# A change to a kernel

A Trainium2 kernel in Tile. Each change is traced through the code before it is run; then its result is given, and at the end why.

## The inputs

From the reference program:

~~~python
D_MODEL = 2048
BATCH = 1
SEQ = 256
DEPTH = 1
GLA_HEADS = 4
GLA_KEY_DIM = D_MODEL // 2
GLA_VALUE_DIM = D_MODEL
GLA_HEAD_K = GLA_KEY_DIM // GLA_HEADS
GLA_HEAD_V = GLA_VALUE_DIM // GLA_HEADS
GK_RANK = 16
GATE_LOGIT_NORMALIZER = 16.0
CHUNK = 64
CONV_WIDTH = D_MODEL
CONV_K = 3
FFN_HIDDEN = ((8 * D_MODEL + 3 * 256 - 1) // (3 * 256)) * 256
EPS = 1e-6
IN_SPLITS = [
    GLA_KEY_DIM,
    GLA_KEY_DIM,
    GLA_VALUE_DIM,
    GLA_VALUE_DIM,
    GK_RANK,
    CONV_WIDTH,
    CONV_WIDTH,
    CONV_WIDTH,
    D_MODEL,
    D_MODEL,
]
IN_COLS = int(sum(IN_SPLITS))
SPLIT_IDX = [int(i) for i in np.cumsum(IN_SPLITS)[:-1]]
kernel_name = "hybrid_gla_shortconv_gated_merge"
_drawn_inputs = setup_inputs
def setup_inputs(seed: int = 0) -> dict:
    key = jax.random.key(seed)
    ks = jax.random.split(key, 12)
    f32 = jnp.float32
    nrm = lambda k, shape, scale: jax.random.normal(k, shape, f32) * scale
    return {
        "x": nrm(ks[0], (BATCH, SEQ, D_MODEL), 1.0),
        "mix_norm_w": 1.0 + nrm(ks[1], (DEPTH, D_MODEL), 0.02),
        "w_in": nrm(ks[2], (DEPTH, D_MODEL, IN_COLS), D_MODEL ** -0.5),
        "w_gk_up": nrm(ks[3], (DEPTH, GK_RANK, GLA_KEY_DIM), GK_RANK ** -0.5),
        "b_gk_up": nrm(ks[4], (DEPTH, GLA_KEY_DIM), 0.1),
        "gla_norm_w": 1.0 + nrm(ks[5], (DEPTH, GLA_HEAD_V), 0.02),
        "conv_w": nrm(ks[6], (DEPTH, CONV_K, CONV_WIDTH), CONV_K ** -0.5),
        "w_out": nrm(ks[7], (DEPTH, D_MODEL, D_MODEL), D_MODEL ** -0.5),
        "ffn_norm_w": 1.0 + nrm(ks[8], (DEPTH, D_MODEL), 0.02),
        "w_gate_up": nrm(ks[9], (DEPTH, D_MODEL, 2 * FFN_HIDDEN), D_MODEL ** -0.5),
        "w_down": nrm(ks[10], (DEPTH, FFN_HIDDEN, D_MODEL), FFN_HIDDEN ** -0.5),
        "final_norm_w": 1.0 + nrm(ks[11], (D_MODEL,), 0.02),
    }
def setup_inputs(seed=0):
    import zlib
    import numpy as np
    out = dict(_drawn_inputs(seed))
    spreads = {}
    factors = {'b_gk_up': 4.433, 'gla_norm_w': 8.0, 'ffn_norm_w': 4.424, 'final_norm_w': 2.909}
    for name, (base, spread) in spreads.items():
        noise = np.random.default_rng([zlib.crc32(name.encode()), seed]).standard_normal(out[name].shape)
        drawn = base * np.exp(spread * noise) if base else spread * noise
        out[name] = __import__('jax').numpy.asarray(drawn.astype(out[name].dtype))
    for name, factor in factors.items():
        out[name] = (out[name] * factor).astype(out[name].dtype)
    return out
~~~

## The kernel

This version passes the check below. Parts that the changes do not touch are left out, as marked.

~~~python
from contextlib import ExitStack
import concourse.bass as bass
import concourse.tile as tile
from concourse import mybir
from concourse._compat import with_exitstack
from concourse.masks import make_identity
F32 = mybir.dt.float32
F32R = mybir.dt.float32r
I8 = mybir.dt.int8
AF = mybir.ActivationFunctionType
ALU = mybir.AluOpType
AX = mybir.AxisListType
P = 128
T = 256
NT = T // P
D = 2048
KC = D // P
H = 4
DK = 256
DV = 512
C = 64
NCH = T // C
# ... lines 23 to 26 left out
PIECE = 1024
# ... lines 28 to 31 left out
GK0 = 6144
GB0 = 6160
GC0 = 8208
XC0 = 10256
MA0 = 12304
MB0 = 14352
def plan():
    groups = []
    def w_in(key, c0, n):
        groups.append((key, "w_in", 0, KC, c0, n))
    for i in range(H):
        w_in(f"k{i}", K0 + i * 256, 256)
        w_in(f"q{i}", Q0 + i * 256, 256)
        w_in(f"v{i}", V0 + i * 512, 512)
    for i in range(4):
        for name, c0 in (("gc", GC0), ("xc", XC0), ("gb", GB0), ("g", G0), ("ma", MA0), ("mb", MB0)):
# ... lines 48 to 65 stand in the diff
        n = PIECE // w
# ... lines 67 to 112 stand in the diff
        count["tick"] += 1
        due = [p for p in pending if p[0] <= count["tick"]]
# ... lines 115 to 120 stand in the diff
        return ready.pop((key, k0))
    def used(n=1):
        count["used"] += n
        for _ in range(n):
            tick()
    def mm3(ps, sh, sl, mh, ml, first, last):
        nc.tensor.matmul(ps, lhsT=sh, rhs=ml, start=first, stop=False)
        nc.tensor.matmul(ps, lhsT=sl, rhs=mh, start=False, stop=False)
        nc.tensor.matmul(ps, lhsT=sh, rhs=mh, start=False, stop=last)
    def tok_piece(ps, t, piece, k0, nk, ah, al):
        hi, lo, n = piece
        ts = slice(t * P, (t + 1) * P)
        for k in range(n):
# ... lines 134 to 140 stand in the diff
                tok_piece(ps[t], t, piece, k0, nk, ah, al)
            used()
        return ps
    def col_piece(ps, piece, k0, ah, al):
        hi, lo, n = piece
        for k in range(n):
            kk = k0 + k
            for m in range(2):
# ... lines 149 to 155 stand in the diff
                if each and key == keys[0]:
                    each(k0)
                used()
# ... lines 159 to 176 stand in the diff
    xh = aT.tile([P, KC, T], F32R, tag="ah", name="xh")
    xl = aT.tile([P, KC, T], F32R, tag="al", name="xl")
    def start(xs, a, b):
        nc.sync.dma_start(xs[:, 0:b - a, :], xt[:, a * T:b * T].rearrange("p (k t) -> p k t", t=T))
        if a == 0:
            nc.sync.dma_start(cols, cols_in)
        for j in range(b - a):
            k = a + j
            nc.scalar.activation(xh[:, k, :], xs[:, j, :], AF.Copy, scale=mixc[:, k:k + 1])
            nc.vector.scalar_tensor_tensor(out=xl[:, k, :], in0=xs[:, j, :], scalar=mixc[:, k:k + 1],
                                           in1=xh[:, k, :].bitcast(F32), op0=ALU.mult, op1=ALU.subtract)
    def split_gkw():
        nc.sync.dma_start(gkr, gkw_in.rearrange("p (k r) -> p k r", r=RANK))
        nc.scalar.copy(gw[:, :, 0:RANK], gkr)
        nc.vector.tensor_tensor(out=gw[:, :, RANK:2 * RANK], in0=gkr, in1=gw[:, :, 0:RANK].bitcast(F32),
                                op=ALU.subtract)
    h = res.tile([P, NT, D], F32, name="h")
    xv = x.rearrange("(t p) d -> p t d", p=P)
    xs0 = wraw.tile([P, 4, T], F32, tag="raw", name="xs")
    hooks[(0, 0)] = lambda: start(xs0, 0, 2)
    hooks[(0, 2)] = lambda: start(xs0[:, 2:4, :], 2, 4)
    hooks[(1, 0)] = split_gkw
    for q in range(1, 4):
        hooks[(2 * q, 0)] = lambda q=q: start(wraw.tile([P, 4, T], F32, tag="raw", name="xs"), 4 * q, 4 * q + 4)
    def square_sum(src, acc):
        junk = junk_pool.tile([P, 512], F32, tag="junk", name="junk")
        nc.scalar.activation(junk[:, :src.shape[-1]], src, AF.Square, accum_out=acc)
# ... lines 204 to 229 stand in the diff
            nc.tensor.matmul(gk_ps, lhsT=gw[:, k, :], rhs=xh[:, k, :], start=False, stop=k == KC - 1)
    ident = const.tile([P, P], F32, name="ident")
# ... lines 232 to 243 stand in the diff
    gks = gpool.tile([96, T], F32R, tag="gks", name="gks")
    def load_h(j):
        nc.sync.dma_start(h[:, :, j * 512:(j + 1) * 512], xv[:, :, j * 512:(j + 1) * 512])
    def load_rest():
        nc.sync.dma_start(gku, gku_in)
        nc.sync.dma_start(gnb, gnw.to_broadcast([P, DV]))
    def make_constants():
# ... lines 251 to 257 stand in the diff
            nc.vector.tensor_copy(mask[:, t, :], maskf)
        nc.gpsimd.memset(restart, 1.0)
        nc.gpsimd.memset(restart.rearrange("p (n c) -> p n c", c=C)[:, :, 0:1], 0.0)
    def x_squares(j):
        for t in range(NT):
            square_sum(h[:, t, j * 512:(j + 1) * 512], ssx4[:, t, j:j + 1])
    def x_rstd():
# ... lines 265 to 271 stand in the diff
            nc.tensor.matmul(rb_ps[:, t * P:(t + 1) * P], lhsT=spread, rhs=ident, start=True, stop=True)
        nc.vector.tensor_copy(rb, rb_ps)
    def split_up():
        nc.scalar.copy(gus, gku)
        nc.vector.tensor_tensor(out=gus[64:96, :], in0=gku[64:96, :], in1=gus[64:96, :].bitcast(F32),
                                op=ALU.subtract)
    later(3, make_constants)
    for j in range(4):
        later(H_AT[j], lambda j=j: load_h(j))
        later(SQ_AT[j], lambda j=j: x_squares(j))
    later(6, load_rest)
    later(9, split_up)
    later(11, x_rstd)
    later(12, spread_rstd)
    first = mm_cols(["k0", "q0"], xh, xl, gk_chunks)
    def split_low():
        nc.vector.tensor_tensor(out=gkl, in0=gk_ps[0:32, :], in1=rb[0:32, :], op=ALU.mult)
        nc.scalar.copy(gks[0:32, :], gkl)
        nc.vector.tensor_tensor(out=gks[32:64, :], in0=gkl, in1=gks[0:32, :].bitcast(F32), op=ALU.subtract)
        nc.scalar.copy(gks[64:96, :], gkl)
# ... lines 292 to 298 stand in the diff
            m = m0 + j
            nc.scalar.activation(za[:, m, :], zp[:, j, :], AF.Abs, bias=bgk[:, m:m + 1])
            nc.vector.tensor_scalar(out=zm[:, m, :], in0=zp[:, j, :], scalar1=bgk[:, m:m + 1], scalar2=0.0,
                                    op0=ALU.add, op1=ALU.min)
    bc = gpool.tile([P, NM, T], F32, tag="bc", name="bc")
    eq = gpool.tile([P, NM, T], F32, tag="eq", name="eq")
    ek = gpool.tile([P, NM, T], F32, tag="ek", name="ek")
    exk = gpool.tile([P, NM, P], F32, tag="exk", name="exk")
    exq = gpool.tile([P, NM, P], F32, tag="exq", name="exq")
    inv = 1.0 / 16.0
    def ch(n):
        return bc[:, :, n * C:(n + 1) * C]
    def last(n):
        return bc[:, :, (n + 1) * C - 1:(n + 1) * C].to_broadcast([P, NM, C])
    def log_decay():
        nc.scalar.activation(za, za, AF.Ln)
        nc.vector.tensor_tensor(out=zm, in0=zm, in1=za, op=ALU.add)
    def sum_decay(m0):
        for m in range(m0, m0 + 4):
            nc.vector.tensor_tensor_scan(out=bc[:, m, :], data0=restart, data1=zm[:, m, :],
                                         initial=0.0, op0=ALU.mult, op1=ALU.add)
    def tables_within():
        for n in (0, 2):
            nc.vector.tensor_tensor(out=eq[:, :, n * C:(n + 1) * C], in0=ch(n), in1=last(n), op=ALU.subtract)
            nc.vector.tensor_copy(eq[:, :, (n + 1) * C:(n + 2) * C], ch(n + 1))
        nc.scalar.activation(ek, eq, AF.Exp, scale=-inv)
    def tables_across():
        nc.gpsimd.tensor_tensor(out=exk[:, :, 0:C], in0=last(0), in1=ch(0), op=ALU.subtract)
        nc.gpsimd.tensor_tensor(out=exk[:, :, 0:C], in0=exk[:, :, 0:C], in1=last(1), op=ALU.add)
        nc.gpsimd.tensor_tensor(out=exk[:, :, C:P], in0=last(1), in1=ch(1), op=ALU.subtract)
        nc.gpsimd.tensor_copy(exq[:, :, 0:C], ch(2))
        nc.gpsimd.tensor_tensor(out=exq[:, :, C:P], in0=ch(3), in1=last(2), op=ALU.add)
        nc.scalar.activation(exk, exk, AF.Exp, scale=inv)
        nc.scalar.activation(exq, exq, AF.Exp, scale=inv)
    def at(tick, fn):
        later(tick - count["tick"], fn)
    at(13, split_low)
    for i in range(4):
        at(14 + i // 2, lambda i=i: decay_logits(2 * i))
    at(17, lambda: nc.scalar.activation(za, za, AF.Sigmoid))
    at(19, log_decay)
    at(20, lambda: sum_decay(0))
    at(21, lambda: sum_decay(4))
    at(22, tables_within)
    at(23, lambda: nc.scalar.activation(eq, eq, AF.Exp, scale=inv))
    at(25, tables_across)
    def decayed(i, kr, qr):
        ms = slice(2 * i, 2 * i + 2)
        for e, r in ((eq, qr), (ek, kr), (exq, qr[:, :, P:T]), (exk, kr[:, :, 0:P])):
# ... lines 348 to 354 stand in the diff
            for j, m in enumerate(ms):
                nc.tensor.matmul(ps[:, t, :], lhsT=ek[:, m, ts], rhs=eq[:, m, ts], start=j == 0, stop=j == 1)
        for j, m in enumerate(ms):
            nc.tensor.matmul(ps[:, 2, :], lhsT=exk[:, m, :], rhs=exq[:, m, :], start=j == 0, stop=j == 1)
        raw = gpool.tile([P, 3, P], F32, tag="scr", name="scr")
        nc.gpsimd.memset(raw[:, 0:2, :], 0.0)
        nc.vector.copy_predicated(out=raw[:, 0:2, :], mask=mask, data=ps[:, 0:2, :])
        nc.scalar.copy(raw[:, 2, :], ps[:, 2, :])
        sh = gpool.tile([P, 3, P], F32R, tag="sch", name="sch", bufs=2)
        nc.scalar.copy(sh, raw)
# ... lines 365 to 376 stand in the diff
        for t in range(NT):
            nc.scalar.copy(o[:, t, hs], ps[t])
            square_sum(o[:, t, hs], sso[:, t, i:i + 1])
    for i in range(H):
        kps, qps = first if i == 0 else mm_cols([f"k{i}"], xh, xl) + mm_cols([f"q{i}"], xh, xl)
        kr = gpool.tile([P, 2, T], F32, tag="kr", name="kr", bufs=2)
        qr = gpool.tile([P, 2, T], F32, tag="qr", name="qr", bufs=2)
        def scale_rows(kps=kps, qps=qps, kr=kr, qr=qr):
            for j in range(2):
                nc.vector.tensor_tensor(out=kr[:, j, :], in0=kps[j], in1=rb, op=ALU.mult)
                nc.vector.scalar_tensor_tensor(out=qr[:, j, :], in0=qps[j], scalar=DK ** -0.5, in1=rb,
                                               op0=ALU.mult, op1=ALU.mult)
        if i == 0:
            at(13, scale_rows)
        else:
            scale_rows()
        now = count["tick"]
        at(max(now + 1, 27 + i), lambda i=i, kr=kr, qr=qr: decayed(i, kr, qr))
        at(max(now + 3, 29 + i), lambda i=i: scores(i))
        vps = mm_tok(f"v{i}", KC, 512, xh, xl)
        vh = gpool.tile([P, NT, DV], F32R, tag="vh", name="vh")
        vl = gpool.tile([P, NT, DV], F32R, tag="vl", name="vl")
        for t in range(NT):
            nc.scalar.activation(vh[:, t, :], vps[t], AF.Copy, scale=r1[:, t:t + 1])
            nc.vector.scalar_tensor_tensor(out=vl[:, t, :], in0=vps[t], scalar=r1[:, t:t + 1],
                                           in1=vh[:, t, :].bitcast(F32), op0=ALU.mult, op1=ALU.subtract)
        at(max(count["tick"] + 1, 31), lambda i=i, vh=vh, vl=vl: attend(i, vh, vl))
    ro = const.tile([P, NT, H], F32, name="ro")
    later(3, lambda: rstd_of(sso, DV, ro))
    mh = ml = ew = None
    def conv(i, u, cv):
        cs = slice(i * 512, (i + 1) * 512)
        taps = ew.tile([P, 3, 512], F32, tag="taps", name="taps")
        nc.scalar.dma_start(taps, conv_w[:, :, cs].to_broadcast([P, 3, 512]))
        u1 = ew.tile([P, NT, 512], F32, tag="u1", name="u1")
        u2 = ew.tile([P, NT, 512], F32, tag="u2", name="u2")
        nc.gpsimd.memset(u1[0:1, 0, :], 0.0)
        nc.gpsimd.memset(u2[0:2, 0, :], 0.0)
        nc.scalar.dma_start(u1[1:113, :, :], u[0:112, :, :])
        nc.scalar.dma_start(u1[113:128, :, :], u[112:127, :, :])
        nc.scalar.dma_start(u1[0:1, 1, :], u[127:128, 0, :])
        nc.scalar.dma_start(u2[2:114, :, :], u[0:112, :, :])
        nc.scalar.dma_start(u2[114:128, :, :], u[112:126, :, :])
        nc.scalar.dma_start(u2[0:2, 1, :], u[126:128, 0, :])
        def taps_of(j):
            return taps[:, j:j + 1, :].to_broadcast([P, NT, 512])
        nc.vector.tensor_tensor(out=u2, in0=u2, in1=taps_of(0), op=ALU.mult)
        nc.vector.tensor_tensor(out=u1, in0=u1, in1=taps_of(1), op=ALU.mult)
        nc.vector.tensor_tensor(out=u1, in0=u1, in1=u2, op=ALU.add)
        nc.vector.tensor_tensor(out=cv, in0=u, in1=taps_of(2), op=ALU.mult)
        nc.vector.tensor_tensor(out=cv, in0=cv, in1=u1, op=ALU.add)
    for i in range(4):
        cs = slice(i * 512, (i + 1) * 512)
# ... lines 430 to 438 stand in the diff
        xc = mm_tok(f"xc{i}", KC, 512, xh, xl)
        for t in range(NT):
            nc.vector.scalar_tensor_tensor(out=u[:, t, :], in0=xc[t], scalar=r1[:, t:t + 1], in1=u[:, t, :],
                                           op0=ALU.mult, op1=ALU.mult)
        yb = ew.tile([P, NT, 512], F32, tag="yb", name="yb")
        later(1, lambda i=i, u=u, yb=yb: conv(i, u, yb))
        gb = mm_tok(f"gb{i}", KC, 512, xh, xl)
        for t in range(NT):
            nc.vector.scalar_tensor_tensor(out=yb[:, t, :], in0=gb[t], scalar=r1[:, t:t + 1], in1=yb[:, t, :],
                                           op0=ALU.mult, op1=ALU.mult)
        g = mm_tok(f"g{i}", KC, 512, xh, xl)
        ya = ew.tile([P, NT, 512], F32, tag="ya", name="ya")
        on = ew.tile([P, NT, 512], F32, tag="u2", name="on")
        for t in range(NT):
            nc.scalar.activation(ya[:, t, :], g[t], AF.Sigmoid, scale=r1[:, t:t + 1])
            nc.vector.scalar_tensor_tensor(out=ya[:, t, :], in0=g[t], scalar=r1[:, t:t + 1], in1=ya[:, t, :],
                                           op0=ALU.mult, op1=ALU.mult)
            nc.vector.scalar_tensor_tensor(out=on[:, t, :], in0=o[:, t, cs], scalar=ro[:, t, i:i + 1], in1=gnb,
                                           op0=ALU.mult, op1=ALU.mult)
        nc.vector.tensor_tensor(out=ya, in0=ya, in1=on, op=ALU.mult)
        ma = mm_tok(f"ma{i}", KC, 512, xh, xl)
        for t in range(NT):
            nc.scalar.activation(on[:, t, :], ma[t], AF.Sigmoid, scale=r1[:, t:t + 1])
        nc.vector.tensor_tensor(out=ya, in0=ya, in1=on, op=ALU.mult)
        mb = mm_tok(f"mb{i}", KC, 512, xh, xl)
        sb = ew.tile([P, NT, 512], F32, tag="u1", name="sb")
        for t in range(NT):
            nc.scalar.activation(sb[:, t, :], mb[t], AF.Sigmoid, scale=r1[:, t:t + 1])
            nc.vector.tensor_tensor(out=sb[:, t, :], in0=sb[:, t, :], in1=yb[:, t, :], op=ALU.mult)
            nc.vector.tensor_tensor(out=sb[:, t, :], in0=sb[:, t, :], in1=ya[:, t, :], op=ALU.add)
            later(2, lambda i=i, t=t, sb=sb: transpose_block(sb[:, t, :], t, mh, ml, 4 * i))
# ... lines 470 to 502 stand in the diff
        nc.scalar.dma_start(ov[:, t, 512:1024], h[:, t, 512:1024])
        nc.vector.scalar_tensor_tensor(out=h[:, t, c0:], in0=h[:, t, c0:], scalar=r3, in1=finb[:, c0:],
# ... lines 505 to 556 stand in the diff
_OUTS = [((256, 2048), "float32")]
def _layout(inputs):
    import numpy as np
    f = {k: np.asarray(v)[0] for k, v in inputs.items() if k != "final_norm_w"}
    x = np.ascontiguousarray(f["x"])
    arrays = {
        "x": x,
        "xt": x.T.reshape(KC, P, T).transpose(1, 0, 2).reshape(P, KC * T),
        "cols": np.concatenate(
            [f["mix_norm_w"].reshape(KC, P).T, f["b_gk_up"].reshape(NM, P).T, f["ffn_norm_w"].reshape(KC, P).T], axis=1
        ),
        "gkw": f["w_in"][:, GK0:GK0 + RANK].reshape(KC, P, RANK).transpose(1, 0, 2).reshape(P, KC * RANK),
        "gku": np.concatenate([f["w_gk_up"]] * 6, axis=0),
        "gnw": f["gla_norm_w"].reshape(1, DV),
        "conv_w": f["conv_w"].reshape(1, 3, D),
        "finw": np.asarray(inputs["final_norm_w"]).reshape(1, D),
    }
    sources = {"w_in": f["w_in"], "w_out": f["w_out"], "w_gu": f["w_gate_up"], "w_dn": f["w_down"]}
    pieces = piece_list()
    for mat, w in sources.items():
        mine = [p for p in pieces if p[1] == mat]
        packed = np.empty((len(mine), P, PIECE), w.dtype)
        for j, (_, _, r0, _, n, c0, width) in enumerate(mine):
            block = w[r0:r0 + n * P, c0:c0 + width].reshape(n, P, width).transpose(1, 0, 2)
            packed[j] = block.reshape(P, PIECE)
        arrays[mat] = packed
    return {k: np.ascontiguousarray(a) for k, a in arrays.items()}
def kernel(**inputs):
# ... lines 585 to 591 left out
    for name, a in _layout(inputs).items():
        arrays[f"in_{name}_dram"] = a
        args.append(nc.dram_tensor(f"in_{name}_dram", a.shape, _mybir.dt.from_np(a.dtype), kind="ExternalInput").ap())
    for i, (shape, dtype) in enumerate(_OUTS):
        dt = _mybir.dt.from_np(_np.dtype(dtype))
        args.append(nc.dram_tensor(f"out_{i}_dram", shape, dt, kind="ExternalOutput").ap())
# ... lines 598 to 601 left out
~~~

## The check

Each version is built for the chip and then run in the instruction-level simulator with its race detector on. The run must end, and the outputs must be finite and agree with the reference within bounds. A version can fail by a data race, a semaphore race, a deadlock, NaN or inf, wrong values, a read of memory that it has not written, or a refusal by the build. The simulator fills memory that was never written with NaN and refuses most reads of bytes that still belong to an earlier tile. Tile gives a tile its slot at its first write; tiles of one tag take their slots in the order in which the code first writes them, while other ready work may be reordered; a deadlock over slots is found when the kernel is built.

## Change 1, to the kernel above

~~~diff
--- before.py
+++ after.py
@@ -48,18 +48,17 @@
             w_in(f"{name}{i}", c0 + i * 512, 512)
     for n in range(4):
         groups.append((f"wo{n}", "w_out", 0, KC, n * 512, 512))
-    for half, (f0, f1) in enumerate(HALVES):
+    for p, (f0, f1) in enumerate(PARTS):
         for f in range(f0, f1):
             groups.append((f"fg{f}", "w_gu", 0, KC, f * 512, 512))
             groups.append((f"fu{f}", "w_gu", 0, KC, FF + f * 512, 512))
-        for n, (c0, w) in enumerate(DOWN[half]):
-            groups.append((f"dn{half}_{n}", "w_dn", f0 * 512, (f1 - f0) * 4, c0, w))
+        for n, (c0, w) in enumerate(DOWN[p]):
+            groups.append((f"dn{p}_{n}", "w_dn", f0 * 512, (f1 - f0) * 4, c0, w))
     return groups
-HALVES = ((0, 6), (6, 11))
-DOWN = (
-    ((0, 512), (512, 512), (1024, 512), (1536, 512)),
-    ((0, 512), (512, 512), (1024, 512), (1536, 256), (1792, 256)),
-)
+PARTS = ((0, 4), (4, 8), (8, 11))
+WHOLE = ((0, 512), (512, 512), (1024, 512), (1536, 512))
+DOWN = (WHOLE, WHOLE, ((0, 512), (512, 512), (1024, 512), (1536, 256), (1792, 256)))
+SEVEN = (0, 2, 4, 6, 8, 10)
 def piece_list():
     out = []
     for key, mat, r0, nk, c0, w in plan():
@@ -67,46 +66,113 @@
         out.append([(key, mat, r0 + k * P, k, min(n, nk - k), c0, w) for k in range(0, nk, n)])
     first = [p for pair in zip(out[0], out[1]) for p in pair]
     return first + [p for g in out[2:] for p in g]
+def seven_list(f):
+    sums = [(f"s{f}", (what, q)) for q in range(4) for what in ("11", "t1", "t3", "t2", "t4")]
+    return sums + [(f"s{f}", (what, q)) for q in range(4) for what in ("21", "22")]
+def eight_list(f):
+    return [(f"{m}{f}", k) for m in ("fg", "fu") for k in range(0, KC, 2)]
+def merged(part):
+    f0, f1 = PARTS[part]
+    sevens = [e for f in range(f0, f1) if f in SEVEN for e in seven_list(f)]
+    eights = [e for f in range(f0, f1) if f not in SEVEN for e in eight_list(f)]
+    total, at = 0, []
+    for e in sevens:
+        total += 2 if e[1][0][0] == "t" else 1
+        at.append(total)
+    places = [(a / total, 0, n, e) for n, (a, e) in enumerate(zip(at, sevens))] if sevens else []
+    places += [((n + 0.9) / len(eights), 1, n, e) for n, e in enumerate(eights)]
+    return [e for _, _, _, e in sorted(places)]
+def stream_list():
+    pieces = [(p[0], p[3]) for p in piece_list()]
+    out = [e for e in pieces if e[0][:2] not in ("fg", "fu", "dn")]
+    for part in range(len(PARTS)):
+        out += merged(part)
+        out += [e for e in pieces if e[0].startswith(f"dn{part}_")]
+    return out
 @with_exitstack
 def block_kernel(ctx, tc, x, xt, cols_in, gkw_in, gku_in, gnw, conv_w, finw, w_in, w_out, w_gu, w_dn, out):
     nc = tc.nc
     mats = {"w_in": w_in, "w_out": w_out, "w_gu": w_gu, "w_dn": w_dn}
     const = ctx.enter_context(tc.tile_pool(name="const", bufs=1))
     res = ctx.enter_context(tc.tile_pool(name="res", bufs=1))
-    wraw = ctx.enter_context(tc.tile_pool(name="wraw", bufs=6))
-    whi = ctx.enter_context(tc.tile_pool(name="whi", bufs=6))
-    wlo = ctx.enter_context(tc.tile_pool(name="wlo", bufs=6))
+    wraw = ctx.enter_context(tc.tile_pool(name="wraw", bufs=5))
+    whi = ctx.enter_context(tc.tile_pool(name="whi", bufs=5))
+    wlo = ctx.enter_context(tc.tile_pool(name="wlo", bufs=5))
     junk_pool = ctx.enter_context(tc.tile_pool(name="junk", bufs=1))
     small = ctx.enter_context(tc.tile_pool(name="small", bufs=2))
     aT = ctx.enter_context(tc.tile_pool(name="aT", bufs=1))
-    pmm = ctx.enter_context(tc.tile_pool(name="pmm", bufs=6, space=bass.MemoryType.PSUM))
-    pax = ctx.enter_context(tc.tile_pool(name="pax", bufs=2, space=bass.MemoryType.PSUM))
-    LOOK = 5
-    stream = piece_list()
-    at_matrix = {}
+    psum = ctx.enter_context(tc.tile_pool(name="psum", bufs=1, space=bass.MemoryType.PSUM))
+    turn = {"b": 0, "ax": 0}
+    def bank(shape, name, tag=None):
+        if tag is None:
+            tag = f"b{turn['b'] % 6}"
+            turn["b"] += 1
+        return psum.tile(shape, F32, tag=tag, name=name)
+    def aux(shape, name):
+        turn["ax"] += 1
+        return bank(shape, name, f"ax{turn['ax'] % 2}")
+    LOOK = 4
+    stream = stream_list()
+    index, rows = {}, {}
+    for key, mat, _, k0, n, _, w in piece_list():
+        index[(key, k0)] = (mat, rows.get(mat, 0), n, w)
+        rows[mat] = rows.get(mat, 0) + 1
     ready = {}
     hooks = {}
     count = {"loaded": 0, "used": 0, "tick": 0}
     pending = []
+    held = {}
+    def fetch(key, k0, pool=wraw, tag="raw"):
+        mat, j, n, w = index[(key, k0)]
+        raw = pool.tile([P, n, w], F32, tag=tag, name=tag)
+        nc.sync.dma_start(raw, mats[mat][j].rearrange("p (k c) -> p k c", c=w))
+        return raw
+    def split_tiles(n, w):
+        return (whi.tile([P, n, w], F32R, tag="hi", name="hi"), wlo.tile([P, n, w], F32R, tag="lo", name="lo"), n)
+    def split(raw, piece, a=0, b=None):
+        hi, lo, n = piece
+        ks = slice(a, b or n)
+        nc.scalar.copy(hi[:, ks, :], raw[:, ks, :])
+        nc.vector.tensor_tensor(out=lo[:, ks, :], in0=raw[:, ks, :], in1=hi[:, ks, :].bitcast(F32), op=ALU.subtract)
+    def sum_of(key, what, q):
+        fg, fu = key.replace("s", "fg"), key.replace("s", "fu")
+        if what == "21":
+            return fetch(fg, 4 * q + 2)
+        if what == "22":
+            return fetch(fu, 4 * q + 2)
+        if what == "11":
+            held["y"] = fetch(fg, 4 * q, dpool, "y")
+            return held["y"]
+        y = held["y"]
+        if what == "t1":
+            held["x"] = fetch(fu, 4 * q, dpool, "x")
+            raw = wraw.tile([P, 2, 512], F32, tag="raw", name="raw")
+            nc.vector.tensor_tensor(out=raw, in0=y, in1=held["x"], op=ALU.add)
+            return raw
+        other = y if what == "t2" else fetch(fu if what == "t3" else fg, 4 * q + 2)
+        x = held["x"]
+        nc.vector.tensor_tensor(out=x, in0=x, in1=other, op=ALU.add)
+        return x
     def load_piece():
         i = count["loaded"]
         count["loaded"] += 1
-        key, mat, _, k0, n, _, w = stream[i]
-        j = at_matrix.get(mat, 0)
-        at_matrix[mat] = j + 1
-        raw = wraw.tile([P, n, w], F32, tag="raw", name="raw")
-        hi = whi.tile([P, n, w], F32R, tag="hi", name="hi")
-        lo = wlo.tile([P, n, w], F32R, tag="lo", name="lo")
-        step = n // 2 if i == 0 else n
-        for a in range(0, n, step):
-            b = a + step
-            if (i, a) in hooks:
-                hooks.pop((i, a))()
-            nc.sync.dma_start(raw[:, a:b, :], mats[mat][j, :, a * w:b * w].rearrange("p (k c) -> p k c", c=w))
-            nc.scalar.copy(hi[:, a:b, :], raw[:, a:b, :])
-            nc.vector.tensor_tensor(out=lo[:, a:b, :], in0=raw[:, a:b, :], in1=hi[:, a:b, :].bitcast(F32),
-                                    op=ALU.subtract)
-        ready[(key, k0)] = (hi, lo, n)
+        key, k0 = stream[i]
+        if isinstance(k0, tuple):
+            raw = sum_of(key, *k0)
+            piece = split_tiles(2, 512)
+            split(raw, piece)
+        else:
+            mat, j, n, w = index[(key, k0)]
+            raw = wraw.tile([P, n, w], F32, tag="raw", name="raw")
+            piece = split_tiles(n, w)
+            step = n // 2 if i == 0 else n
+            for a in range(0, n, step):
+                b = a + step
+                if (i, a) in hooks:
+                    hooks.pop((i, a))()
+                nc.sync.dma_start(raw[:, a:b, :], mats[mat][j, :, a * w:b * w].rearrange("p (k c) -> p k c", c=w))
+                split(raw, piece, a, b)
+        ready[(key, k0)] = piece
     def later(delay, fn):
         pending.append((count["tick"] + delay, fn))
     def tick():
@@ -115,6 +181,13 @@
         for p in due:
             pending.remove(p)
             p[1]()
+        if spaced and spaced[0][0] <= count["tick"] and count["tick"] >= count["free"]:
+            spaced.pop(0)[1]()
+            count["free"] = count["tick"] + 2
+    spaced = []
+    count["free"] = 0
+    def one_at_a_time(delay, fn):
+        spaced.append((count["tick"] + delay, fn))
     def take(key, k0):
         while count["loaded"] < len(stream) and count["loaded"] <= count["used"] + LOOK:
             load_piece()
@@ -134,7 +207,7 @@
             kk = k0 + k
             mm3(ps, ah[:, kk, ts], al[:, kk, ts], hi[:, k, :], lo[:, k, :], kk == 0, kk == nk - 1)
     def mm_tok(key, nk, w, ah, al):
-        ps = [pmm.tile([P, w], F32, tag="mm", name=f"{key}_{t}") for t in range(NT)]
+        ps = [bank([P, w], f"{key}_{t}") for t in range(NT)]
         for k0 in range(0, nk, PIECE // w):
             piece = take(key, k0)
             for t in range(NT):
@@ -149,7 +222,7 @@
                 ms = slice(m * P, (m + 1) * P)
                 mm3(ps[m], hi[:, k, ms], lo[:, k, ms], ah[:, kk, :], al[:, kk, :], kk == 0, kk == KC - 1)
     def mm_cols(keys, ah, al, each=None):
-        ps = {key: [pmm.tile([P, T], F32, tag="mm", name=f"{key}_{m}") for m in range(2)] for key in keys}
+        ps = {key: [bank([P, T], f"{key}_{m}") for m in range(2)] for key in keys}
         for k0 in range(0, KC, 4):
             for key in keys:
                 col_piece(ps[key], take(key, k0), k0, ah, al)
@@ -159,18 +232,18 @@
         return [ps[key] for key in keys]
     cols = const.tile([P, 40], F32, name="cols")
     mixc, bgk, ffc = cols[:, 0:16], cols[:, 16:24], cols[:, 24:40]
-    warm = const.tile([P, 512], mybir.dt.bfloat16, name="warm")
+    mix = ExitStack()
+    mpool = ctx.enter_context(tc.tile_pool(name="mpool", bufs=1))
+    gla = ExitStack()
+    gpool = gla.enter_context(tc.tile_pool(name="gpool", bufs=1))
+    warm = gpool.tile([P, 512], mybir.dt.bfloat16, name="warm")
     nc.vector.memset(warm, 0.0)
     spare = const.tile([P, 2], F32, name="spare")
     nc.vector.memset(spare, 0.0)
     nc.scalar.copy(spare[:, 1:2], spare[:, 0:1])
-    warm_ps = pax.tile([P, 512], F32, tag="ax", name="warm_ps")
+    warm_ps = aux([P, 512], "warm_ps")
     for i in range(WARM):
         nc.tensor.matmul(warm_ps, lhsT=warm[:, :P], rhs=warm, start=True, stop=True)
-    mix = ExitStack()
-    mpool = mix.enter_context(tc.tile_pool(name="mpool", bufs=1))
-    gla = ExitStack()
-    gpool = gla.enter_context(tc.tile_pool(name="gpool", bufs=1))
     gw = gpool.tile([P, KC, P], F32R, tag="bc", name="gw")
     nc.gpsimd.memset(gw.bitcast(F32)[:, :, 32:P], 0.0)
     gkr = gpool.tile([P, KC, RANK], F32, tag="gkr", name="gkr")
@@ -204,26 +277,37 @@
     def rstd_of(ss, n, r):
         nc.scalar.activation(r, ss, AF.Sqrt, bias=eps, scale=1.0 / n)
         nc.vector.reciprocal(r, r)
-    def transpose_gain(c0, hi, lo):
-        ps = pax.tile([P, 2, T], F32, tag="ax", name="tr")
-        for j in range(2):
-            for t in range(NT):
-                nc.tensor.transpose(out=ps[:, j, t * P:(t + 1) * P],
-                                    in_=h[:, t, (c0 + j) * P:(c0 + j + 1) * P], identity=ident)
-        for j in range(2):
-            c = c0 + j
-            nc.scalar.activation(hi[:, c, :], ps[:, j, :], AF.Copy, scale=ffc[:, c:c + 1])
-            nc.vector.scalar_tensor_tensor(out=lo[:, c, :], in0=ps[:, j, :], scalar=ffc[:, c:c + 1],
-                                           in1=hi[:, c, :].bitcast(F32), op0=ALU.mult, op1=ALU.subtract)
-    def transpose_block(src, t, hi, lo, c0):
-        ps = pax.tile([P, 4, P], F32, tag="ax", name="trb")
+    def transpose_gain(q, hi, lo, shi, slo):
+        raw = dpool.tile([P, 4, T], F32, tag="sg7", name="hraw")
+        for m in range(2):
+            ps = aux([P, 2, T], "tr")
+            for j in range(2):
+                for t in range(NT):
+                    c = 4 * q + 2 * m + j
+                    nc.tensor.transpose(out=ps[:, j, t * P:(t + 1) * P], in_=h[:, t, c * P:(c + 1) * P], identity=ident)
+            for j in range(2):
+                c = 4 * q + 2 * m + j
+                nc.scalar.activation(raw[:, 2 * m + j, :], ps[:, j, :], AF.Copy, scale=ffc[:, c:c + 1])
+        cs = slice(4 * q, 4 * q + 4)
+        nc.scalar.copy(hi[:, cs, :], raw)
+        nc.vector.tensor_tensor(out=lo[:, cs, :], in0=raw, in1=hi[:, cs, :].bitcast(F32), op=ALU.subtract)
+        sums = dpool.tile([P, 4, 2, P], F32, tag="sg8", name="hsum")
+        a11, a21 = raw[:, 0:2, 0:P], raw[:, 0:2, P:T]
+        a12, a22 = raw[:, 2:4, 0:P], raw[:, 2:4, P:T]
+        for s, p, m in ((0, a21, a22), (1, a11, sums[:, 0]), (2, a21, a11), (3, a12, sums[:, 1])):
+            nc.vector.tensor_tensor(out=sums[:, s], in0=p, in1=m, op=ALU.subtract)
+        nc.scalar.copy(shi[:, q], sums)
+        nc.vector.tensor_tensor(out=slo[:, q], in0=sums, in1=shi[:, q].bitcast(F32), op=ALU.subtract)
+    def transpose_block(src, t, hi, lo, c0, ps=None):
+        if ps is None:
+            ps = aux([P, 4, P], "trb")
         for j in range(4):
             nc.tensor.transpose(out=ps[:, j, :], in_=src[:, j * P:(j + 1) * P], identity=ident)
         ts = slice(t * P, (t + 1) * P)
         nc.scalar.copy(hi[:, c0:c0 + 4, ts], ps)
         nc.vector.tensor_tensor(out=lo[:, c0:c0 + 4, ts], in0=ps,
                                 in1=hi[:, c0:c0 + 4, ts].bitcast(F32), op=ALU.subtract)
-    gk_ps = pax.tile([P, T], F32, tag="ax", name="gk_ps")
+    gk_ps = aux([P, T], "gk_ps")
     def gk_chunks(k0):
         for k in range(k0, k0 + 4):
             nc.tensor.matmul(gk_ps, lhsT=gw[:, k, :], rhs=xl[:, k, :], start=k == 0, stop=False)
@@ -232,12 +316,12 @@
     ones = const.tile([P, P], F32, name="ones")
     eps = const.tile([P, 1], F32, name="eps")
     gnb = const.tile([P, DV], F32, name="gnb")
-    mask = const.tile([P, NT, P], I8, name="mask")
-    restart = const.tile([P, T], F32, name="restart")
+    mask = gpool.tile([P, NT, P], I8, name="mask")
+    restart = gpool.tile([P, T], F32, name="restart")
     ssx4 = const.tile([P, NT, 4], F32, name="ssx4")
     ssx = const.tile([P, NT], F32, name="ssx")
     r1 = const.tile([P, NT], F32, name="r1")
-    rb = const.tile([P, T], F32, name="rb")
+    rb = gpool.tile([P, T], F32, name="rb")
     gku = gpool.tile([P, NT * DV], F32, tag="vl", name="gku")[0:96, :]
     gus = gpool.tile([P, NT * DV], F32R, tag="vh", name="gus")[0:96, :]
     gkl = gpool.tile([32, T], F32, tag="gkl", name="gkl")
@@ -251,7 +335,7 @@
         make_identity(nc, ident)
         nc.gpsimd.memset(ones, 1.0)
         nc.gpsimd.memset(eps, EPS)
-        maskf = const.tile([P, P], F32, name="maskf")
+        maskf = gpool.tile([P, P], F32, name="maskf")
         nc.gpsimd.affine_select(out=maskf, in_=ones, pattern=[[1, P]], compare_op=ALU.is_ge,
                                 fill=0.0, base=0, channel_multiplier=-1)
         for t in range(NT):
@@ -265,7 +349,7 @@
         nc.vector.tensor_reduce(out=ssx, in_=ssx4, axis=AX.X, op=ALU.add)
         rstd_of(ssx, D, r1)
     def spread_rstd():
-        rb_ps = pax.tile([P, T], F32, tag="ax", name="rb_ps")
+        rb_ps = aux([P, T], "rb_ps")
         for t in range(NT):
             spread = small.tile([P, P], F32, tag="spread", name="spread")
             nc.vector.tensor_scalar(out=spread, in0=ones, scalar1=r1[:, t:t + 1], scalar2=None, op0=ALU.mult)
@@ -292,7 +376,7 @@
     za = gpool.tile([P, NM, T], F32, tag="ek", name="za")
     zm = gpool.tile([P, NM, T], F32, tag="eq", name="zm")
     def decay_logits(m0):
-        zp = pax.tile([P, 2, T], F32, tag="ax", name="zp")
+        zp = aux([P, 2, T], "zp")
         for j in range(2):
             nc.tensor.matmul(zp[:, j, :], lhsT=gus[:, (m0 + j) * P:(m0 + j + 1) * P], rhs=gks, start=True, stop=True)
         for j in range(2):
@@ -348,7 +432,7 @@
             nc.vector.tensor_tensor(out=e[:, ms], in0=e[:, ms], in1=r, op=ALU.mult)
     sc = {}
     def scores(i):
-        ps = pax.tile([P, 3, P], F32, tag="ax", name="sc_ps")
+        ps = aux([P, 3, P], "sc_ps")
         ms = (2 * i, 2 * i + 1)
         for t in range(NT):
             ts = slice(t * P, (t + 1) * P)
@@ -365,12 +449,12 @@
         sl = gpool.tile([P, 3, P], F32R, tag="scl", name="scl", bufs=2)
         nc.vector.tensor_tensor(out=sl, in0=raw, in1=sh.bitcast(F32), op=ALU.subtract)
         sc[i] = (sh, sl)
-    o = mpool.tile([P, NT, D], F32, name="o")
+    o = mpool.tile([P, NT, D], F32, tag="o", name="o")
     sso = const.tile([P, NT, H], F32, name="sso")
     def attend(i, vh, vl):
         hs = slice(i * DV, (i + 1) * DV)
         sh, sl = sc.pop(i)
-        ps = [pax.tile([P, DV], F32, tag="ax", name="o_ps") for t in range(NT)]
+        ps = [aux([P, DV], "o_ps") for t in range(NT)]
         mm3(ps[0], sh[:, 0, :], sl[:, 0, :], vh[:, 0, :], vl[:, 0, :], True, True)
         mm3(ps[1], sh[:, 2, :], sl[:, 2, :], vh[:, 0, :], vl[:, 0, :], True, False)
         mm3(ps[1], sh[:, 1, :], sl[:, 1, :], vh[:, 1, :], vl[:, 1, :], False, True)
@@ -430,9 +514,10 @@
         gc = mm_tok(f"gc{i}", KC, 512, xh, xl)
         if ew is None:
             gla.close()
+            mpair = ctx.enter_context(tc.tile_pool(name="mpair", bufs=1))
             ew = mix.enter_context(tc.tile_pool(name="ew", bufs=1))
-            mh = ew.tile([P, KC, T], F32R, name="mh")
-            ml = ew.tile([P, KC, T], F32R, name="ml")
+            mh = mpair.tile([P, KC, T], F32R, tag="mh", name="mh")
+            ml = mpair.tile([P, KC, T], F32R, tag="ml", name="ml")
         u = ew.tile([P, NT, 512], F32, tag="u", name="u")
         for t in range(NT):
             nc.scalar.activation(u[:, t, :], gc[t], AF.Copy, scale=r1[:, t:t + 1])
@@ -470,33 +555,35 @@
     hh = aT.tile([P, KC, T], F32R, tag="ah", name="hh")
     hl = aT.tile([P, KC, T], F32R, tag="al", name="hl")
     ssh = const.tile([P, NT, 4], F32, name="ssh")
+    mix.close()
+    dpool = ctx.enter_context(tc.tile_pool(name="dpool", bufs=1))
+    sh = mpool.tile([P, 4, 4, 2, P], F32R, tag="o", name="sh")
+    sl = dpool.tile([P, 4, 4, 2, P], F32R, name="sl")
     for n in range(4):
         cs = slice(n * 512, (n + 1) * 512)
         po = mm_tok(f"wo{n}", KC, 512, mh, ml)
         for t in range(NT):
             nc.vector.tensor_tensor(out=h[:, t, cs], in0=po[t], in1=h[:, t, cs], op=ALU.add)
             square_sum(h[:, t, cs], ssh[:, t, n:n + 1])
-        later(1, lambda n=n: transpose_gain(4 * n, hh, hl))
-        later(1, lambda n=n: transpose_gain(4 * n + 2, hh, hl))
+        later(1, lambda n=n: transpose_gain(n, hh, hl, sh, sl))
     r2 = const.tile([P, NT], F32, name="r2")
     def ffn_rstd():
         s = const.tile([P, NT], F32, name="ssh2")
         nc.vector.tensor_reduce(out=s, in_=ssh, axis=AX.X, op=ALU.add)
         rstd_of(s, D, r2)
     later(1, ffn_rstd)
-    fpool = finb = None
-    nd = len(DOWN[1])
+    nd = len(DOWN[-1])
     ssf = const.tile([P, NT, nd], F32, name="ssf")
     ov = out.rearrange("(t p) d -> p t d", p=P)
     def finish(t):
-        c0 = DOWN[1][-1][0]
+        c0 = DOWN[-1][-1][0]
         part = const.tile([P, 1], F32, name=f"part{t}")
         nc.vector.tensor_reduce(out=part, in_=ssf[:, t, 0:nd - 1], axis=AX.X, op=ALU.add)
         nc.vector.tensor_scalar(out=part, in0=part, scalar1=1.0 / D, scalar2=EPS, op0=ALU.mult, op1=ALU.add)
         r3 = const.tile([P, 1], F32, name=f"r3_{t}")
         nc.scalar.activation(r3, ssf[:, t, nd - 1:nd], AF.Sqrt, bias=part, scale=1.0 / D)
         nc.vector.reciprocal(r3, r3)
-        c0, w = DOWN[1][-1]
+        c0, w = DOWN[-1][-1]
         nc.vector.tensor_scalar(out=h[:, t, 0:512], in0=h[:, t, 0:512], scalar1=r3, scalar2=None, op0=ALU.mult)
         nc.sync.dma_start(ov[:, t, 0:512], h[:, t, 0:512])
         nc.scalar.activation(h[:, t, 512:1024], h[:, t, 512:1024], AF.Copy, scale=r3)
@@ -505,52 +592,127 @@
                                        op0=ALU.mult, op1=ALU.mult)
         nc.vector.tensor_scalar(out=h[:, t, 1024:c0], in0=h[:, t, 1024:c0], scalar1=r3, scalar2=None, op0=ALU.mult)
         nc.sync.dma_start(ov[:, t, 1024:], h[:, t, 1024:])
-    for half, (f0, f1) in enumerate(HALVES):
+    def quad(ps, pair, piece, first, last):
+        hi, lo, n = piece
+        for j in range(n):
+            ah, al = pair(j)
+            mm3(ps, ah, al, hi[:, j, :], lo[:, j, :], first and j == 0, last and j == n - 1)
+    def block_of(t, c0):
+        ts = slice(t * P, (t + 1) * P)
+        return lambda j: (hh[:, c0 + j, ts], hl[:, c0 + j, ts])
+    def sum_block(s, q):
+        return lambda j: (sh[:, q, s, j, :], sl[:, q, s, j, :])
+    def silu_gain(dst, src, t):
+        nc.scalar.activation(dst, src, AF.Sigmoid, scale=r2[:, t:t + 1])
+        times(dst, src, t)
+    def times(dst, src, t):
+        nc.vector.scalar_tensor_tensor(out=dst, in0=src, scalar=r2[:, t:t + 1], in1=dst, op0=ALU.mult, op1=ALU.mult)
+    def eights(f, put):
+        sg = dpool.tile([P, NT, 512], F32, tag="sg8", name="sg8")
+        for m in ("fg", "fu"):
+            ps = [bank([P, 512], f"{m}{f}_{t}", tag) for t, tag in enumerate(("b5", "ax1"))]
+            for k0 in range(0, KC, 2):
+                piece = yield
+                for t in range(NT):
+                    tok_piece(ps[t], t, piece, k0, KC, hh, hl)
+            for t in range(NT):
+                if m == "fg":
+                    silu_gain(sg[:, t, :], ps[t], t)
+                else:
+                    times(sg[:, t, :], ps[t], t)
+                    put(3, sg[:, t, :], t)
+    sevens_done = [0]
+    def sevens(f, put):
+        turn7 = 2 * sevens_done[0]
+        sevens_done[0] += 1
+        pa, pb, pc, pd, pe = (bank([P, 512], f"p{f}_{i}", f"b{(turn7 + i) % 5}") for i in range(5))
+        sg = dpool.tile([P, NT, 512], F32, tag="sg7", name="sg7")
+        v2, v3, g1, u1 = (dpool.tile([P, 512], F32, tag=n, name=n) for n in ("v2", "v3", "g1", "u1"))
+        for q in range(4):
+            for ps, pair in ((pa, block_of(0, 4 * q)), (pb, sum_block(0, q)), (pd, sum_block(2, q)),
+                             (pc, sum_block(1, q)), (pe, block_of(1, 4 * q + 2))):
+                piece = yield
+                quad(ps, pair, piece, q == 0, q == 3)
+                if q < 3:
+                    continue
+                if ps is pa:
+                    nc.scalar.copy(v2, pa)
+                elif ps is pc:
+                    nc.vector.tensor_tensor(out=v2, in0=pc, in1=v2, op=ALU.subtract)
+                    nc.vector.tensor_tensor(out=v3, in0=pd, in1=v2, op=ALU.add)
+                    nc.vector.tensor_tensor(out=u1, in0=pb, in1=v3, op=ALU.add)
+                elif ps is pe:
+                    nc.vector.tensor_tensor(out=g1, in0=pe, in1=v3, op=ALU.subtract)
+                    silu_gain(sg[:, 1, :], g1, 1)
+                    times(sg[:, 1, :], u1, 1)
+                    put(5, sg[:, 1, :], 1)
+        for q in range(4):
+            for ps, pair in ((pa, block_of(0, 4 * q + 2)), (pb, sum_block(3, q))):
+                piece = yield
+                hi, lo, n = piece
+                for j in range(n):
+                    ah, al = pair(j)
+                    nc.tensor.matmul(ps, lhsT=ah, rhs=lo[:, j, :], start=False, stop=False, skip_group_check=True)
+                    nc.tensor.matmul(ps, lhsT=al, rhs=hi[:, j, :], start=False, stop=False, skip_group_check=True)
+                    nc.tensor.matmul(ps, lhsT=ah, rhs=hi[:, j, :], start=False, stop=q == 3 and j == n - 1,
+                                     skip_group_check=True)
+                if q == 3 and ps is pa:
+                    silu_gain(sg[:, 0, :], pa, 0)
+        nc.vector.tensor_tensor(out=u1, in0=pb, in1=v2, op=ALU.add)
+        times(sg[:, 0, :], u1, 0)
+        put(4, sg[:, 0, :], 0)
+    def hidden(part, acth, actl):
+        f0, f1 = PARTS[part]
+        order = [f for f in range(f0, f1)]
+        going = {}
+        def begin(f):
+            def put(delay, src, t):
+                one_at_a_time(delay, lambda: transpose_act(src, t, acth, actl, 4 * (f - f0)))
+            g = (sevens if f in SEVEN else eights)(f, put)
+            next(g)
+            return g
+        for key, k0 in merged(part):
+            f = int(key.lstrip("sfgu"))
+            if f not in going:
+                going[f] = begin(f)
+            try:
+                going[f].send(take(key, k0))
+            except StopIteration:
+                pass
+            used()
+    def transpose_act(src, t, hi, lo, c0):
+        transpose_block(src, t, hi, lo, c0, bank([P, 4, P], "trb", "ax0"))
+    finb = None
+    for half, (f0, f1) in enumerate(PARTS):
         nk = (f1 - f0) * 4
-        acth = actl = None
-        for f in range(f0, f1):
-            pg = mm_tok(f"fg{f}", KC, 512, hh, hl)
-            if fpool is None:
-                mix.close()
-                fpool = ctx.enter_context(tc.tile_pool(name="fpool", bufs=1))
-                finb = fpool.tile([P, D], F32, name="finb")
-                nc.scalar.dma_start(finb, finw.to_broadcast([P, D]))
-            if acth is None:
-                acth = fpool.tile([P, 24, T], F32R, tag="acth", name="acth")
-                actl = fpool.tile([P, 24, T], F32R, tag="actl", name="actl")
-            sg = fpool.tile([P, NT, 512], F32, tag="sg", name="sg", bufs=2)
-            for t in range(NT):
-                nc.scalar.activation(sg[:, t, :], pg[t], AF.Sigmoid, scale=r2[:, t:t + 1])
-                nc.vector.scalar_tensor_tensor(out=sg[:, t, :], in0=pg[t], scalar=r2[:, t:t + 1],
-                                               in1=sg[:, t, :], op0=ALU.mult, op1=ALU.mult)
-            pu = mm_tok(f"fu{f}", KC, 512, hh, hl)
-            for t in range(NT):
-                nc.vector.scalar_tensor_tensor(out=sg[:, t, :], in0=pu[t], scalar=r2[:, t:t + 1],
-                                               in1=sg[:, t, :], op0=ALU.mult, op1=ALU.mult)
-                later(1, lambda f=f, t=t, sg=sg, a=acth, b=actl, f0=f0:
-                      transpose_block(sg[:, t, :], t, a, b, 4 * (f - f0)))
+        acth = mpair.tile([P, 16, T], F32R, tag="mh", name="acth")
+        actl = mpair.tile([P, 16, T], F32R, tag="ml", name="actl")
+        hidden(half, acth, actl)
+        if half == len(PARTS) - 1:
+            finb = mpool.tile([P, D], F32, tag="o", name="finb")
+            nc.scalar.dma_start(finb, finw.to_broadcast([P, D]))
         for n, (c0, w) in enumerate(DOWN[half]):
             cs = slice(c0, c0 + w)
             key = f"dn{half}_{n}"
-            last = half == 1 and n == nd - 1
+            last = half == len(PARTS) - 1 and n == nd - 1
             if not last:
                 pd = mm_tok(key, nk, w, acth, actl)
             else:
-                pd = [pmm.tile([P, w], F32, tag="mm", name=f"{key}_{t}") for t in range(NT)]
+                pd = [bank([P, w], f"{key}_{t}") for t in range(NT)]
                 ks = range(0, nk, PIECE // w)
-                held = [take(key, k0) for k0 in ks]
+                kept = [take(key, k0) for k0 in ks]
             for t in range(NT):
                 if last:
-                    for k0, piece in zip(ks, held):
+                    for k0, piece in zip(ks, kept):
                         tok_piece(pd[t], t, piece, k0, nk, acth, actl)
                 nc.vector.tensor_tensor(out=h[:, t, cs], in0=pd[t], in1=h[:, t, cs], op=ALU.add)
-                if half == 1:
+                if half == len(PARTS) - 1:
                     square_sum(h[:, t, cs], ssf[:, t, n:n + 1])
                     if not last:
                         nc.vector.tensor_tensor(out=h[:, t, cs], in0=h[:, t, cs], in1=finb[:, cs], op=ALU.mult)
                     else:
                         finish(t)
-    assert not pending and not ready and count["loaded"] == len(stream)
+    assert not pending and not spaced and not ready and count["loaded"] == len(stream)
 H_AT = (2, 4, 6, 8)
 SQ_AT = (5, 7, 9, 11)
 WARM = 9
~~~

### Trace

1. Diff inventory.
- `plan`: `PARTS = ((0,4),(4,8),(8,11))` replace two halves, with `DOWN` to match.
- `seven_list`, `eight_list`, `merged`, `stream_list`: a new order of weight pieces.
- Pools: `wraw`/`whi`/`wlo` go from 6 to 5 bufs and `LOOK` to 4. One PSUM pool has tags b0..b5, ax0, ax1.
- `fetch`, `split`, `sum_of`, `load_piece`: sums of weight blocks through `dpool` tags y and x.
- `tick`: a second queue, `spaced`, releases at most one job every two ticks.
- `mm_tok`, `mm_cols` and the `aux` users: new bank tags.
- `mpool` moves to `ctx`; `warm`, `mask`, `restart`, `rb`, `maskf` move to `gpool`.
- `transpose_gain`: builds `hh`/`hl` and the sums `sh`/`sl`.
- `mpair`: tags mh and ml, later reused by `acth`/`actl`. `mix.close()` comes earlier, followed by `dpool`.
- `eights`, `sevens`, `hidden`, `transpose_act`, and the down loop.

2. PSUM banks. Six b tags plus two ax tags at one buffer make 8 banks. The largest tiles, `[P, 512]` and `[P, 2, T]` in F32, are 2048 bytes, one bank. In a part, `eights` holds b5 and ax1, `sevens` holds five tags of b0..b4, and `transpose_act` uses ax0. These are disjoint, so the two interleaved groups never share a zero region.

3. Is the product algebra right? With B11=fg upper, B21=fg lower, B12=fu upper and B22=fu lower, the weight sums are: t1 = fg_u+fu_u, t3 = fu_u+fu_l, t2 = fu_u+fu_l+fg_u, t4 = that plus fg_l. `x` accumulates in the order t3, t2, t4, as `seven_list` does. The activation sums are S0=a21-a22, S1=a11-S0, S2=a21-a11, S3=a12-S1.
For t=1 gate: `v2 = pc - pa`, `v3 = pd + v2`, `g1 = pe - v3`. With pc=(a11-a21+a22)(fu_u+fu_l+fg_u), pa=a11·fg_u, pd=(a21-a11)(fu_u+fg_u), pe=a22·t4, the fu terms cancel: pd+pc leaves a22(fu_u+fg_u) plus (a11-a21+a22)fu_l. Thus v3 = a22(fu_u+fg_u) + (a11-a21+a22)fu_l - a11·fg_u + 0.
The fg_u part of pd+pc-pa is a22-a11, and pe-v3 gives a11·fg_u + a22·fg_l - (a11-a21)fu_l. The target is a21·fg_u + a22·fg_l, so this needs the pairing rechecked.

4. Correction to step 3: the code pairs `pd` with `sum_block(2, q)` in third place, and the third weight entry is t3 = fu_u+fu_l, not t1. `pb` with S0 takes t1. Then pd=(a21-a11)(fu_u+fu_l), and pd+pc = a22(fu_u+fu_l)+(a11-a21+a22)fg_u. So v3 = a22(fu_u+fu_l)+(a22-a21)fg_u, and pe-v3 = a22·fg_l + a21·fg_u. The gate matches. `u1 = pb + v3` gives a21·fu_u + a22·fu_l, which also matches. For t=0, `pa` gains a12·fg_l, and `pb` gains S3·fu_l, then v2. S0(fg_u+fu_u) + S1(fu_u+fu_l+fg_u) - a11·fg_u + (a12-S1)fu_l = a11·fu_u + a12·fu_l. The algebra closes.

5. Does the reopened group survive? `sevens` adds to `pa` and `pb` with `start=False` after they were read. The Trainium skill's PSUM page allows a synchronised read in mid-group, and in this kernel only `start` clears bits. Each has its own bank, so the bits remain set.

6. Does `mix.close()` precede pending reads of `sb`? Yes: `later(2, ...)` for i=3 is still pending. The transposes are traced at the second tick of `wo0`, and the first `dpool` write (`hraw`) comes after all eight pieces of `wo0`. Overwriting is behind the reads in code order; what the builder does with a closed pool is not printed, so nothing rests on it.

7. Are the hidden chunks written before the down matmuls read them? Order at the end of part 0: one seven weighs 4·9+8 = 44, two weigh 88. The last two seven entries sit at 87/88 = 0.9886 and 1.0. There are 32 eight entries, the last at 31.9/32 = 0.9969. So the tail is: seven, last eight (fu3, k0=14), last seven (s2, ("22",3)).

8. Let the tick be c when the last eight entry is sent. It runs `put(3, sg[:, t, :], t)` for t=0 and 1: two entries due at c+3. `used()` gives c+1. The last seven runs `put(4, sg[:, 0, :], 0)`: due c+5, third in line. `used()` gives c+2. The earlier `put(5, ...)` for f=2 came at 80/88, about eleven entries before, and has drained.

9. `dn0_0`: nk=16, w=512, two chunks per piece, one tick after each.
- Piece 0 (kk 0,1) at c+2, then tick c+3 pops f=3 t=0; `free` = c+5.
- Piece 1 (kk 2,3), tick c+4: `free` blocks.
- Piece 2 (kk 4,5), tick c+5 pops f=3 t=1; `free` = c+7.
- Piece 3 (kk 6,7), tick c+6: the third entry is due, but `count["tick"] >= count["free"]` is 6 against 7, so it stays.
- Piece 4 (kk 8,9) is traced at c+6.
- Tick c+7 pops f=2, t=0.

10. Which chunks does that entry write? `4 * (f - f0)` with f=2 is 8, so `hi[:, 8:12, 0:128]`. Piece 4 reads `ah[:, kk, ts]` with kk=8 and t=0, that is `acth[:, 8, 0:128]`, and `actl` likewise. Is there another writer? f=2's other `put` is for t=1, columns 128..255; `transpose_act` is the only writer of `acth`. The read is therefore traced before its write, and dependency tracking can only order the later write behind it. The bytes belong to the earlier `mh`, tag "mh", same slot.

11. Other parts: part 1 has the same tail with f=6 at chunk 8. Part 2 has its last eight at 15.9/16 = 0.994, again between 0.9886 and 1, and f=10 at chunk 8. The same lateness recurs.

12. Remaining places. `finb` takes tag "o" after the last reads of `sh`. `rb`, `mask` and `restart` have their last uses before `gla.close()`. `raw`, `hi` and `lo` with five slots match at most five pieces loaded ahead of use. No earlier slot cycle shows.

13. Forecast: the certain fault is the read of `acth[:, 8, 0:128]` in piece 4 of `dn0_0`, one tick ahead of its transpose. The simulator refuses bytes that still belong to `mh`. If stale values were let through, wrong values would follow. Less certain is the closed `ew` pool of step 6.

Verdict before the run: it reads memory that it has not written, or goes out of bounds (chance of passing: 7 in 100).

### Result

The version read memory that it had not written, or went out of bounds.

~~~text
RuntimeError: Attempt to read data for sbuf tensor acth_6535 (id: 1021) accessed memory that's potentially conflicting with
  - mh_2249 (line 519, id: 317)
~~~

## Trying a fix

Steps 7 to 10 found it: `acth_6535` is part 0's `acth`, read before its late transpose, over `mh_2249` of tag "mh". Every transpose must be traced before its down reads. In `dn2_0`, piece 2 has the same slip for f=9, t=1, so `hidden` should empty `spaced`.

~~~diff
--- before.py
+++ after.py
@@ -681,4 +681,6 @@
                 pass
             used()
+        while spaced:
+            spaced.pop(0)[1]()
     def transpose_act(src, t, hi, lo, c0):
         transpose_block(src, t, hi, lo, c0, bank([P, 4, P], "trb", "ax0"))
~~~

Each part's last three transposes are now traced before its first down matmul, so all chunks of `acth` and `actl` are written in time. They share `ax0` and run in series, but wait only on work traced earlier, so no slot cycle arises. Spacing elsewhere stays. The remaining risk is a fault behind the first: parts 1 and 2, the reuse of tag "o" by `finb`, and the rounding of the combined products were not reached. Chance of passing: 86 in 100.

The patched version passed the check.

The run confirms the patched order: the check passes through all three parts. No run kept the old schedule in parts 1 and 2, so the slip in `dn2_0` rests on the count, and no chip ran it. The patch cures the fault. It gives up the two-tick spacing for the last three transposes of each part. By the count, `put(2, ...)` for the eights would also be in time, releasing at c+2, c+4 and c+6, without slack.

## Why change 1 failed

Code order decides: Tile draws a read's dependency on a write only when the write is traced first. `count["free"] = count["tick"] + 2` spaces the tail's three jobs, while the down loop consumes two chunks per tick in index order, though f=2 finishes after f=3.

The earlier kernel queued each half's last transposes with `later(1, ...)`, and their chunks came last in the down loop.

A chip would be harmed: by the code's order, the matmul takes stale `mh` data.

The trace in hindsight. The forecast was right. Steps 7 to 10 decided it, and their counts hold: 87/88, 31.9/32, release at c+7 against the read at c+6.

Step 3 is false in "pd=(a21-a11)(fu_u+fg_u)": the third weight entry is t3, so pd is (a21-a11)(fu_u+fu_l). The values of v3 and of pe-v3 that step 3 draws from it are false with it. Step 4 corrects this and its algebra holds.

Step 11's recurrence in parts 1 and 2 follows from the code but was not run. In part 2 it names only f=10; f=9 is late too, since its t=1 transpose comes at c+5 and kk=4 is read at c+4. Step 6 left the closed pool open; the patched version changes nothing there and passes, which eases that doubt for the simulator only. It also leaves the reopened `pa` and `pb` groups of step 5 as they were.

To carry over. When a change queues producers with delays or a minimum spacing, or alters the order in which they finish, count the tick of each queued write against the tick of the consumer's first read of that chunk.
